# A change to a kernel

A Trainium2 kernel in raw Bass. Each change is traced through the code before it is run; then its result is given, and at the end why.

## The inputs

From the reference program:

~~~python
D_MODEL = 1024
BATCH = 1
SEQ = 256
DEPTH = 1
DEC_BATCH = 8
DEC_SEQ = 1
PAST_LEN = 2048
PAGE_SIZE = 128
D_RNN = D_MODEL
RNN_HEADS = 16
RNN_BLOCK = D_RNN // RNN_HEADS
CONV_W = 4
RG_C = 8.0
SSD_EXPAND = 2
D_INNER = SSD_EXPAND * D_MODEL
SSD_HEAD_DIM = 64
SSD_HEADS = D_INNER // SSD_HEAD_DIM
SSD_GROUPS = 4
HEADS_PER_GROUP = SSD_HEADS // SSD_GROUPS
D_STATE = 128
SSD_CONV_DIM = D_INNER + 2 * SSD_GROUPS * D_STATE
CHUNK = 128
N_EXPERTS = 32
TOP_K = 4
D_EXPERT = D_MODEL
SWIGLU_LIMIT = 7.0
SWIGLU_ALPHA = 1.702
EXPERT_BLOCK = 128
EPS = 1e-6
IN_SPLITS = (D_RNN,
             2 * D_RNN,
             2 * D_RNN + D_INNER,
             2 * D_RNN + D_INNER + SSD_CONV_DIM,
             2 * D_RNN + D_INNER + SSD_CONV_DIM + SSD_HEADS,
             2 * D_RNN + D_INNER + SSD_CONV_DIM + SSD_HEADS + D_MODEL)
N_IN = IN_SPLITS[-1] + D_MODEL
kernel_name = 'hybrid_rglru_ssd_moe_step'
~~~

The reference program's inputs, by name, type and shape:

~~~text
x_prompt: float32 [1, 256, 1024]
x_sample: float32 [8, 1, 1024]
state_lru_conv: float32 [1, 8, 3, 1024]
state_lru_h: float32 [1, 8, 1024]
state_ssd_conv: float32 [1, 8, 3, 3072]
state_ssd: float32 [1, 8, 32, 64, 128]
norm_mix: float32 [1, 1024]
w_in: float32 [1, 1024, 9248]
conv_lru_w: float32 [1, 4, 1024]
conv_lru_b: float32 [1, 1024]
w_rg: float32 [1, 16, 64, 64]
b_rg: float32 [1, 16, 64]
w_ig: float32 [1, 16, 64, 64]
b_ig: float32 [1, 16, 64]
lam: float32 [1, 1024]
w_proj_a: float32 [1, 1024, 1024]
conv_ssd_w: float32 [1, 4, 3072]
conv_ssd_b: float32 [1, 3072]
dt_bias: float32 [1, 32]
a_log: float32 [1, 32]
d_skip: float32 [1, 32]
ssd_norm: float32 [1, 2048]
w_proj_b: float32 [1, 2048, 1024]
w_out: float32 [1, 1024, 1024]
norm_ffn: float32 [1, 1024]
w_router: float32 [1, 1024, 32]
b_router: float32 [1, 32]
w_gate_up: float32 [1, 32, 1024, 2048]
b_gate_up: float32 [1, 32, 2048]
w_down: float32 [1, 32, 1024, 1024]
b_down: float32 [1, 32, 1024]
norm_final: float32 [1024]
~~~

## The kernel

This version passes the check below. Parts that the changes do not touch are left out, as marked.

~~~python
from contextlib import ExitStack
import concourse.bass as bass
from concourse import mybir
from concourse.alu_op_type import AluOpType as ALU
ACT = mybir.ActivationFunctionType
F32 = mybir.dt.float32
U32 = mybir.dt.uint32
I32 = mybir.dt.int32
AXX = mybir.AxisListType.X
P = 128
D = 1024
KT = D // P
TP = 256
TS = 8
# ... lines 15 to 20 left out
HEADS, HD, GROUPS, NS = 32, 64, 4, 128
HPG = HEADS // GROUPS
E, TOPK, SLOTS = 32, 4, 64
# ... lines 24 to 32 left out
FILLED = sum(map(len, FILL))
SLOT = 2048
# ... lines 35 to 39 left out
QUAD = 4 * SLOTS
# ... lines 41 to 44 left out
def build(nc, a):
    with ExitStack() as ctx:
        def sb(name, shape, dt=F32):
            return ctx.enter_context(nc.sbuf_tensor(name, shape, dt))
        def sem(name):
            return ctx.enter_context(nc.semaphore(name))
        ring = sb("ring", [P, NSLOT * SLOT])
        pc_t = sb("plain_conv", [P, (NPLAIN + NCONV) * NT])
        plain_t, conv_t = pc_t[:, 0:NPLAIN * NT], pc_t[:, NPLAIN * NT:(NPLAIN + NCONV) * NT]
        xT_t = sb("xT", [P, KT * NT])
        exn_t = sb("exn", [P, SLOT + KT * NT])
        ex_t, xnT_t = exn_t[:, 0:SLOT], exn_t[:, SLOT:SLOT + KT * NT]
        ident = sb("ident", [P, P])
        ones = sb("ones", [P, P])
        before = sb("before", [P, P])
        cmask = sb("cmask", [P, P])
        slot_no = sb("slot_no", [P, (MAXP + 1) * SLOTS])
        cvec = sb("cvec", [P, CW + 1, NCONV])
        vec = sb("vec", [P, 88])
        rstd_t = sb("rstd", [P, 4 * NT])
# ... lines 65 to 70 stand in the diff
        ex = ex_t[0:HEADS, 0:P].rearrange("p (h c) -> p h c", c=P // HEADS)
        stream = [ring[:, s * SLOT:(s + 1) * SLOT] for s in range(NSLOT)]
        wide = [ring[:, s * WIDE:(s + 1) * WIDE] for s in range(6)]
        wide += [exn_t[:, 0:WIDE], pc_t[:, NPLAIN * NT - SLOT:NPLAIN * NT + SLOT]]
        A0 = 4 * SLOT
        def arena(start, size):
            return ring[:, A0 + start:A0 + start + size]
        cin = arena(0, NCONV * CIN).rearrange("p (t n) -> p t n", n=CIN)
        T0 = NCONV * CIN
        x_sq = [arena(T0, D), arena(T0 + D, D), arena(T0 + 2 * D, D)]
        x_diag = arena(T0 + 3 * D, 3 * P).rearrange("p (t n) -> p t n", n=P)
        rows_c = arena(T0 + 3 * D + 3 * P, P)
        ssq0, rms0 = small[:, 136:139], small[:, 140:143]
# ... lines 84 to 93 left out
        lt = [small[:, 8 * i:8 * i + 8] for i in range(5)]
        h0T = small[:, 64:128].rearrange("p (t b) -> p t b", b=TS)
        dsk = small[:, 128:130]
# ... lines 97 to 108 left out
        tok = small[:, 384:512].rearrange("p (w h) -> p w h", w=4)
        last = small[:, 512:576].rearrange("p (c h) -> p c h", c=2)
        wdec = small[:, 576:672].rearrange("p (w h) -> p w h", w=3)
        tmp_s = small[:, 192:384]
# ... lines 113 to 126 left out
        x_s = small[:, 256:384].rearrange("p (l b) -> p l b", b=TS)
        xds = small[:, 256:384].rearrange("p (t b) -> p t b", b=TS)
        ys = small[:, 0:128].rearrange("p (t b) -> p t b", b=TS)
# ... lines 130 to 133 left out
        pick = plain_t[:, 6656:6656 + 3 * QUAD].rearrange("p (t w s) -> p t w s", t=3, w=4)
        u_tok = conv_t[:, SLOT:SLOT + 3 * D].rearrange("p (t d) -> p t d", t=3)
        rows_out = u_tok
# ... lines 137 to 151 left out
        slot_of = scratch(3, E + 2)
# ... lines 153 to 164 left out
        def xt_at(u, c, n):
            return xt_halves[u][c // 4][:, QUAD * (c % 4):QUAD * (c % 4) + n]
        w_router = plain_t[:, 3 * D:3 * D + KT * E].rearrange("p (k e) -> p k e", k=KT)
        b_router = small[:, 672:704]
        n_ffn_x = small[:, 704:712]
        column_of = small[:, 712:728].rearrange("p (g c) -> p g c", g=GROUPS)
        eps_col = small[:, 728:729]
        row_of = arena(6144, GROUPS * P).rearrange("p (g c) -> p g c", g=GROUPS)[0:GROUPS]
        y_rms = rstd[0:GROUPS, 0, :]
        ROWS = (P, P, TS)
# ... lines 175 to 178 left out
        ps = [ctx.enter_context(nc.psum_tensor(f"bank{i}", [P, 512], F32)) for i in range(8)]
# ... lines 180 to 200 left out
                nc.tensor.wait_ge(emptied[who], nth[prev] + 1)
            return bank(name)
        def take_bank(eng, name):
            eng.wait_ge(filled, index[name] + 1)
            return bank(name)
        names = """a_ready scale_ready y_half y_half_copied ac_stored acc2_emptied acc_emptied acc_ready bc_stored bias_loaded cdec_exp
            cdec_ready comb_emptied comb_filled consts_set conv_done conv_step da_exp dec_exp dec_in diag_ready
            dskip_loaded dskip_spread dt_exp dt_z ex_set fin_filled fin_rms final_loaded half0_landed half1_landed fs_stored0 fs_stored1
            g1_ready ga_ready gated_ready gates_exp gates_in gates_loaded gates_set gates_zeroed gu_emptied h_ready
            ha_ready heads_loaded hist_loaded hist_stored hl_stored ht_filled ht_ready ident_set lam_abs lam_exp
            m_ready mark_ready merged_ready out_ready outer_ready passes_ready pg_filled pg_marked pg_ready pgt_ready
            pick_e_ready pick_ready sum_half rms_ready router_loaded sg_ready silu_done smp_ready sq_sum sqrt_done
# ... lines 213 to 219 stand in the diff
        m_spread, c_spread = [sem(f"m_spread{i}") for i in range(2)], [sem(f"c_spread{i}") for i in range(2)]
        x_loaded = [sem(f"x_loaded{t}") for t in range(3)]
        bc_landed = [sem(f"bc_landed{i}") for i in range(2)]
        w_landed = [sem(f"w_landed{i}") for i in range(MSLOT)]
        p_comb = ps[6:8]
        p_u = [[ps[2], ps[6]], [ps[3], ps[7]], [ps[4], ps[0]]]
        u_junk = [[plain_t[:, o:o + 512] for o in pair] for pair in ((512, 1536), (1024, 2048), (2560, 4608))]
        p_logits, p_rank0, p_rank12, p_total = ps[5], ps[1], ps[2], ps[1]
        p_first = [[ps[3], ps[4]], [ps[5], ps[6]], [ps[2], ps[2]], [ps[3], ps[3]]]
        p_xt, p_y, p_ht, p_pg = ps[0:4], ps[4:6], ps[6], ps[7]
        p_rows = [ps[0:2], ps[2:4], ps[6:8]]
        p_gu = [ps[0:2], ps[2:4]]
# ... lines 232 to 240 left out
        def mm(out, w, x, start, stop):
            return nc.tensor.matmul(out, w, x, start=start, stop=stop)
        block = ctx.enter_context(nc.Block())
        @block.sync
        def _(sp):
# ... lines 246 to 292 left out
            for w, k in ((a["w_proj_a"], KT), (a["w_proj_b"], 2 * KT), (a["w_out"], KT)):
                width = SLOT // k
                wv = w[0].rearrange("(k p) c -> p k c", p=P)
                for c in range(D // width):
# ... lines 297 to 302 left out
                    if k == 2 * KT and c == 4:
                        sp.wait_ge(S["yz_ready"], GROUPS + 1)
# ... lines 305 to 325 left out
            def load_pair(i, r, j, first=0, final=False):
                for c in range(first, CHUNKS):
# ... lines 328 to 335 left out
            load_pair(0, 0, 0, first=MSLOT)
            sp.dma_start(n_final, a["norm_final"].rearrange("(o d) -> o d", o=1).to_broadcast([P, D])).then_inc(S["final_loaded"], 16)
# ... lines 338 to 345 left out
            with sp.If(n_passes > 1):
# ... lines 347 to 360 left out
        def _(pool):
            link = linker(pool, pool_step)
            nc.gpsimd.memset(ones[:, :], 1.0)
            link(nc.gpsimd.memset(ident[:, :], 0.0))
            nc.gpsimd.affine_select(out=ident[:, :], in_=ident[:, :], compare_op=ALU.not_equal, fill=1.0,
# ... lines 366 to 388 left out
            def outer_product(i):
                nc.gpsimd.tensor_tensor(outer[0], bc[0][:, i, 0].unsqueeze(1).to_broadcast([P, 16, NS]),
                                        x_s[:, :, i].unsqueeze(2).to_broadcast([P, 16, NS]), ALU.mult).then_inc(S["outer_ready"], 1)
# ... lines 392 to 397 left out
            def spread(dst, c, g, landed):
                nc.gpsimd.dma_start(dst, ac_dram[HPG * g:HPG * g + HPG, CHUNK * c:CHUNK * c + CHUNK].unsqueeze(0)
                                    .to_broadcast([P, HPG, CHUNK])).then_inc(landed, 16)
            def load_bc(half):
                for g in range(GROUPS):
                    src = bc_dram[4 * half:4 * half + 4, :].rearrange("b (w g n) -> g b w n", w=2, g=GROUPS)[g]
                    nc.gpsimd.dma_start(bc[half][32 * g:32 * g + 32], src.unsqueeze(0).to_broadcast([32, 4, 2, NS])).then_inc(bc_landed[half], 16)
# ... lines 405 to 458 left out
        def _(act):
            act.dma_start(x_rows[:, 1, :], a["x_prompt"][0, P:2 * P, :]).then_inc(x_loaded[1], 16)
            rows = [("conv_ssd_w", 0, 96, "o j (t c) -> (o j t) c"), ("conv_ssd_b", 96, 24, "o (t c) -> (o t) c")]
            for name, r, n, pat in rows:
                act.dma_start(rows_a[r:r + n, :], a[name].rearrange(pat, c=P)).then_inc(S["vec_loaded"], 16)
            rows = [("conv_lru_w", 0, 32, "o j (t c) -> (o j t) c"), ("conv_lru_b", 32, 8, "o (t c) -> (o t) c"),
                    ("norm_ffn", 80, 8, "o (t c) -> (o t) c"), ("norm_mix", 88, 8, "o (t c) -> (o t) c")]
            for name, r, n, pat in rows:
# ... lines 467 to 472 left out
            def take_x(ks):
                for k in ks:
                    b = take_bank(act, f"x{k}")
                    nc.scalar.copy(xT[:, k, :], b[:, 0:NT]).then_inc(emptied["s"], 1)
# ... lines 477 to 480 left out
            def take_tiles(first, end):
                for t in range(first, end):
                    act.wait_ge(S["acc_ready"], t + 1)
                    if t < NCONV:
                        nc.scalar.copy(cin[:, t, HIST:HIST + TP], ps[t % 2][:, 0:TP])
                        nc.scalar.copy(cin[:, t, S_IN + HIST * TS:CIN], ps[t % 2][:, TP:NT]).then_inc(S["acc_emptied"], 1)
                    elif t < NCONV + NPLAIN:
                        to = t - NCONV if t < 56 else (t - 56 + GB if t < 64 else t - 64 + GA)
                        nc.scalar.copy(plain[:, to, :], ps[t % 2][:, 0:NT]).then_inc(S["acc_emptied"], 1)
                    else:
                        nc.scalar.copy(xnT[:, t - NCONV - NPLAIN, :], ps[t % 2][:, 0:NT]).then_inc(S["acc_emptied"], 1)
# ... lines 492 to 507 left out
            for q in range(8):
                b = take_bank(act, f"ho{q}")
                nc.scalar.copy(hist_out[0:35, 512 * q:512 * q + 512], b[0:35, :]).then_inc(emptied["s"], 1)
# ... lines 511 to 518 left out
            for c in range(2):
                b = take_bank(act, f"bt{c}")
                nc.scalar.copy(b_tok[:, c].rearrange("p g n -> p (g n)"), b[:, :]).then_inc(emptied["s"], 1)
            for c in range(2):
                b = take_bank(act, f"cb{c}")
                nc.scalar.copy(cb[:, c].rearrange("p g n -> p (g n)"), b[:, :]).then_inc(emptied["s"], 1)
            for w in range(2):
                b = take_bank(act, f"bc{w}")
                nc.scalar.copy(bc_rows[0:TS, 512 * w:512 * w + 512], b[0:TS, :]).then_inc(emptied["s"], 1)
# ... lines 528 to 551 left out
            for q in range(2):
                b = take_bank(act, f"hl{q}")
                nc.scalar.copy(h_out_t[0:9, 512 * q:512 * q + 512], b[0:9, :]).then_inc(emptied["s"], 1)
# ... lines 555 to 557 left out
            for g in range(GROUPS):
# ... lines 559 to 561 left out
                nc.scalar.copy(s0T[:, 512 * g:512 * g + 512], b[:, :]).then_inc(emptied["s"], 1)
# ... lines 563 to 565 left out
                nc.scalar.copy(fin_st[:, g % 2].rearrange("p t n -> p (t n)"), b[:, :]).then_inc(emptied["s"], 1)
# ... lines 567 to 603 left out
            first = 48 + FILLED
            take_tiles(first, first + 2)
            outer_product(4)
            take_tiles(first + 2, first + 3)
            act.wait_ge(bc_landed[1], 64)
            outer_product(5)
            take_tiles(first + 3, first + 5)
            outer_product(6)
            take_tiles(first + 5, first + 7)
            outer_product(7)
            take_tiles(first + 7, first + 8)
            act.wait_ge(S["acc_emptied"], 56)
            nc.scalar.activation(plain[:, Z:Z + 16, :], plain[:, Z:Z + 16, :], ACT.Silu).then_inc(S["z_silu"], 1)
            take_tiles(first + 8, first + 9)
            def square_gated(tiles, cols, n):
                act.wait_ge(S["yz_ready"], n)
                nc.scalar.activation(plain[:, Z + tiles[0]:Z + tiles[1], cols], yT[:, tiles[0]:tiles[1], cols], ACT.Square).then_inc(S["ysq_ready"], 1)
            for g in range(GROUPS):
                square_gated((4 * g, 4 * g + 4), slice(0, TP), g + 1)
                if g % 2:
                    take_tiles(first + 9 + g // 2, first + 10 + g // 2)
            take_tiles(first + 11, 74)
            square_gated((0, 16), slice(TP, NT), GROUPS + 1)
# ... lines 627 to 635 left out
            act.dma_start(b_router, a["b_router"].to_broadcast([P, E])).then_inc(S["router_loaded"], 16)
# ... lines 637 to 640 left out
            def square_u(t, h):
                act.wait_ge(S["u_filled"], 3 * h + t + 1)
                nc.scalar.activation(u_junk[t][h][0:ROWS[t], :], p_u[t][h][0:ROWS[t], :], ACT.Square,
                                     accum_out=ssq_h[0:ROWS[t], t, h:h + 1]).then_inc(S["usq_ready"], 1)
            def root_u(t):
                act.wait_ge(S["part_ready"], t + 1)
                act.wait_ge(S["usq_ready"], 4 + t)
                nc.scalar.activation(ssq[0:ROWS[t], t:t + 1], ssq_h[0:ROWS[t], t, 1:2], ACT.Sqrt, bias=ssq_p[0:ROWS[t], t:t + 1],
# ... lines 649 to 654 left out
            for h in range(2):
                for t, n in enumerate(ROWS):
                    act.wait_ge(S["rstd_ready"], t + 1)
                    nc.scalar.activation(u_tok[0:n, t, 512 * h:512 * h + 512], p_u[t][h][0:n, :], ACT.Copy,
                                         scale=rstd_u[0:n, t:t + 1]).then_inc(S["u_taken"], 1)
            def take_xt(g, u, b, banks, split=False):
                act.wait_ge(S["xt_filled"], 4 * g + b + 1)
                for c in (2 * b, 2 * b + 1):
                    o = 0 if split else QUAD * (c % 2)
                    ins = nc.scalar.activation(xt_at(u, c, QUAD), banks[c % 2][:, o:o + QUAD], ACT.Copy, scale=n_ffn_x[:, c:c + 1])
# ... lines 665 to 668 left out
            def take_hidden(m, w):
                act.wait_ge(S["ht_filled"], m + 1)
                nc.scalar.copy(ht[:, w].rearrange("p c s -> p (c s)"), p_ht[:, :]).then_inc(S["ht_ready"], 1)
            def take_gathered(g, u, b):
                take_xt(g, u, b, [p_xt[b % 2]] * 2)
            act.wait_ge(S["nffx_loaded"], 16)
            for b in range(2):
                take_xt(0, 0, b, p_first[b], True)
            act.wait_ge(S["gates_in"], 3)
            for t, n in enumerate(ROWS):
                ins = nc.scalar.activation(gates[0:n, t, :], gates[0:n, t, :], ACT.Exp)
            ins.then_inc(S["gates_exp"], 1)
            act.wait_ge(S["comb_emptied"], 2)
            act.wait_ge(S["bias_loaded"], 80)
            nc.scalar.copy(y_out[:, 0:1], y_out[:, 0:1]).then_inc(S["y_copied"], 1)
            act.wait_ge(S["passes_ready"], 1)
            n_passes = act.value_load(passes[0:1, 0:1], min_val=1, max_val=MAXP)
            def take_pair(p, quad, u, r, final=False, first=False):
                i = PAIRS * p + 2 * quad + r
                g = QUADS * p + quad + 1
                if first:
                    take_xt(g - 1, u, 2, p_first[2])
                    with act.If(p < 1):
# ... lines 692 to 697 stand in the diff
                nc.scalar.copy(pgt, p_pg[:, 0:NT]).then_inc(S["pgt_ready"], 1)
                squash(2 * i + 1)
                if not (final and r):
                    if not final:
                        take_gathered(g, 1 - u, 2 * r)
                    take_hidden(2 * i + 1, 1)
                    if not final:
                        take_gathered(g, 1 - u, 2 * r + 1)
                    act.wait_ge(S["w_used"], CHUNKS * i + CHUNKS)
                    for h in range(2):
                        ins = nc.scalar.copy(y_out[:, 512 * h:512 * h + 512], p_y[h][:, :])
                    ins.then_inc(S["y_copied"], 1)
# ... lines 710 to 713 left out
                nc.scalar.copy(y_out[:, 0:512], p_y[0][:, :]).then_inc(S["y_half_copied"], 1)
            with act.Fori(0, n_passes) as p:
                with act.If(p > 0):
                    for b in range(2):
                        take_xt(QUADS * p, 0, b, p_first[b], True)
                take_pair(p, 0, 0, 0, first=True)
# ... lines 720 to 726 left out
            def square_rows(t, h):
                n = ROWS[t]
# ... lines 729 to 731 left out
            def root_rows(t):
                n = ROWS[t]
# ... lines 734 to 746 left out
        def _(pe):
            pe.wait_ge(S["ident_set"], 1)
            def turn(out, src, k):
                return nc.tensor.transpose(out, src, ident[0:k, 0:k])
            def keep_clock(n):
                for _ in range(n):
                    mm(ps[1][:, 0:P], ident[:, :], ident[:, :], True, True)
# ... lines 754 to 756 left out
            def turn_x(ks):
                for k in ks:
                    b = open_bank(f"x{k}")
                    for t, n in enumerate(ROWS):
# ... lines 761 to 769 left out
            for t, n in enumerate(ROWS):
                pe.wait_ge(S["x_diag"], t + 1)
                ins = mm(b[:, P * t:P * t + n], ones[0:n, :], x_diag[0:n, t, 0:n], True, True)
# ... lines 773 to 775 left out
            def in_tile(g, t):
# ... lines 777 to 779 left out
                first = isinstance(g, int) and g == t == 0
                if not first:
                    pe.wait_ge(S["acc_emptied"], 8 * g + t - 1)
                for k in range(KT):
                    w = stream[slot][:, 256 * k + P * m:256 * k + P * m + P]
                    if first:
                        pe.wait_ge(S["xn_ready"], k + 1)
                    ins = mm(ps[m][:, 0:NT], w, xnT[:, k, :], k == 0, k == KT - 1)
# ... lines 788 to 813 left out
            for k in range(KT):
                ins = mm(b[0:HEADS, 0:NT], wdt[:, k, :], xnT[:, k, :], k == 0, k == KT - 1)
# ... lines 816 to 821 left out
            mm(b[:, 128:192], ones[0:HEADS, :], diag, True, True).then_inc(filled, 1)
# ... lines 823 to 840 left out
            for c in range(2):
                b = open_bank(f"cb{c}")
                for g in range(GROUPS):
                    w = slice(CHUNK * c, CHUNK * c + CHUNK)
                    ins = mm(b[:, P * g:P * g + P], conv[:, BT + g, w], conv[:, CT + g, w], True, True)
# ... lines 846 to 849 left out
            mm(b[:, 0:TS], w, dtT[:, TP:NT], True, True)
            mm(b[:, TS:2 * TS], w, acT[:, TP:NT], True, True).then_inc(filled, 1)
# ... lines 852 to 858 left out
            for t in range(KT):
                for w, n in enumerate(("rg", "ig")):
                    b = open_bank(f"{n}{t}")
                    mm(b[:, 0:NT], gw[:, w, t, :], conv[:, LX + t, :], True, True).then_inc(filled, 1)
# ... lines 863 to 869 left out
            for g in range(GROUPS):
# ... lines 871 to 873 left out
                mm(b[:, :], b_tok[:, 0, g, :], xw[g % 2][:, 0].rearrange("p h q -> p (h q)"), True, True).then_inc(filled, 1)
                b = open_bank(f"fs{g}")
                for j in range(4):
                    for c in range(2):
                        ins = mm(b[:, P * j:P * j + P], xw[g % 2][:, 1 + c, 2 * j:2 * j + 2, :].rearrange("p h q -> p (h q)"),
                                 b_tok[:, c, g, :], c == 0, c == 1)
                ins.then_inc(filled, 1)
            def ssd(c):
                for g in range(GROUPS):
# ... lines 883 to 889 left out
                    for h in range(HPG):
                        out = b[64 * (h % 2):64 * (h % 2) + 64, P * (h // 2):P * (h // 2) + P]
                        ins = mm(out, xd[:, c, HPG * g + h, :], m_dec[i % 2][:, h, :], True, c == 0)
                        if c == 1:
                            ins = mm(out, s0T[:, HD * (HPG * g + h):HD * (HPG * g + h) + HD], c_dec[g % 2][:, h, :], False, True)
# ... lines 895 to 899 left out
            def project(g0, k_tiles, x_of, tiles0, first=0, end=8, ready=None):
                per = 16 // k_tiles
                for t in range(first, end):
                    c, m = t // per, t % per
                    s, n = c % 4, tiles0 + t
                    if m == 0:
                        pe.wait_ge(landed[s], 16 * (g0 + c // 4) + 16)
                    if n < 10:
                        pe.wait_ge(S["acc_emptied"], 72 + n - 1)
                    else:
                        pe.wait_ge(S["acc2_emptied"], n - 9)
                    for k in range(k_tiles):
                        if t == 0 and ready:
                            pe.wait_ge(*ready(k))
                        width = SLOT // k_tiles
                        w = stream[s][:, width * k + P * m:width * k + P * m + P]
                        ins = mm(ps[n % 2][:, 0:NT], w, x_of(k), k == 0, k == k_tiles - 1)
# ... lines 917 to 930 stand in the diff
                mm(b[:, 0:NT], row_of[:, g, :], y_rms, True, True).then_inc(filled, 1)
            project(10, 16, lambda k: yT[:, k, :], 8, ready=lambda k: (emptied["v"], nth[f"gb{k // 4}"] + 1) if k % 4 == 3 else (S["y_final"], 3 * (k // 4) + k % 4 + 1))
            def add_zeros(start, stop):
                return mm(p_logits[:, 0:3 * E], cmask[0:1, :], cmask[0:1, 0:3 * E], start, stop)
            def logits_step(k):
                pe.wait_ge(S["acc2_emptied"], KT + k + 1)
                for t, n in enumerate(ROWS):
                    mm(p_logits[0:n, E * t:E * t + E], xT[:, k, P * t:P * t + n], w_router[:, k, :], False, False)
                if k == KT - 1:
                    add_zeros(False, True).then_inc(S["logits_filled"], 1)
            def turn_u(t, h, js):
                n = ROWS[t]
                for j in js:
# ... lines 944 to 946 left out
            def keep_busy(bank, n):
                for _ in range(n):
                    mm(bank[:, 256:256 + P], ident[:, :], ident[:, :], True, True)
# ... lines 950 to 969 left out
            mm(p_rank0[:, 0:E], before[:, :], mark[:, 0, :], True, True).then_inc(S["rank0_filled"], 1)
            pe.wait_ge(S["bias_loaded"], 80)
            pe.wait_ge(S["comb_emptied"], 2)
            pe.wait_ge(S["u_taken"], 2)
            keep_busy(p_first[0][0], 4)
            pe.wait_ge(S["mark_ready"], 2)
            mm(p_rank12[:, 0:E], ones[:, :], mark[:, 0, :], True, False)
            mm(p_rank12[:, 0:E], before[:, :], mark[:, 1, :], False, True)
            mm(p_rank12[0:TS, E:2 * E], ones[:, 0:TS], mark[:, 0, :], True, False)
            mm(p_rank12[0:TS, E:2 * E], ones[:, 0:TS], mark[:, 1, :], False, False)
            mm(p_rank12[0:TS, E:2 * E], before[0:TS, 0:TS], mark[0:TS, 2, :], False, True).then_inc(S["rank12_filled"], 1)
            pe.wait_ge(S["rank0_taken"], 1)
            mm(p_total[:, 0:E], ones[:, :], mark[:, 0, :], True, False).then_inc(S["fin_filled"], 5)
# ... lines 983 to 997 stand in the diff
            for t in range(3):
                pe.wait_ge(S["pick0_ready"], t + 1)
                for c in range(4):
                    first_part(c, t)
            pe.wait_ge(S["passes_ready"], 1)
            n_passes = pe.value_load(passes[0:1, 0:1], min_val=1, max_val=MAXP)
            pe.wait_ge(S["u_taken"], 6)
            def turn_hidden(m):
                pe.wait_ge(S["ha_ready"], m + 1)
                cols = ha.rearrange("p (i s) -> p s i", s=4)
                for c in range(4):
                    ins = turn(p_ht[:, P * c:P * c + P], cols[:, c, :], P)
                ins.then_inc(S["ht_filled"], 1)
            def combine(i, c):
                pe.wait_ge(S["comb_emptied"], KT * i + c + 1)
                mm(p_comb[c % 2][:, 0:NT], y_out[:, P * c:P * c + P], pgt, True, True).then_inc(S["comb_filled"], 1)
            def turn_rest(t):
                n = ROWS[t]
                for h in range(2):
                    for c in range(4):
                        mm(p_rows[t][h][0:n, P * c:P * c + P], xT[:, 4 * h + c, P * t:P * t + n], ident[:, :], c == 0, False)
            def add_last(t, h):
                n = ROWS[t]
                mm(p_rows[t][h][0:n, :], pgt[:, P * t:P * t + n], y_out[:, 512 * h:512 * h + 512], False, True).then_inc(S["fin_filled"], 1)
            def pair(p, quad, u, r, final=False, first=False):
# ... lines 1023 to 1033 left out
                def bias(x):
                    for n in range(4):
                        mm(p_gu[x][n // 2][SLOTS * (n % 2):SLOTS * (n % 2) + SLOTS, :],
                           pick_e[E * n:E * n + E, x, :], e_bias[E * n:E * n + E, :], True, False)
                def gate_up(x, kk):
                    w = arrived(4 * x + kk)
                    for k in (2 * kk, 2 * kk + 1):
                        for n in range(4):
                            o = 2 * D * (k % 2) + 512 * n
                            ins = mm(p_gu[x][n // 2][SLOTS * (n % 2):SLOTS * (n % 2) + SLOTS, :],
                                     xt_at(u, k, QUAD)[:, PAIR * r + SLOTS * x:PAIR * r + SLOTS * x + SLOTS],
# ... lines 1045 to 1054 left out
                def down_part(w, x, kk, c, h):
                    return mm(p_y[h][SLOTS * x:SLOTS * x + SLOTS, :], ht[:, x, c, SLOTS * kk:SLOTS * kk + SLOTS],
# ... lines 1057 to 1080 left out
                if not first:
                    pe.wait_ge(S["xt_ready"], filled_by_now)
                bias(0)
                for kk in range(4):
                    if first:
                        pe.wait_ge(S["xt_ready"], 4 * g + kk + 1)
                    gate_up(0, kk)
                    if first and kk < 2:
                        for c in (4 + 2 * kk, 5 + 2 * kk):
                            gather(p_first[2 + kk][0], c)
                    if first and kk == 1:
                        with pe.If(p < 1):
                            pe.wait_ge(S["gates_set"], 3)
# ... lines 1094 to 1102 stand in the diff
                    elif kk >= 2:
                        for c in range(3 * kk - 6, 3 * kk - 3):
                            combine(i, c)
                bias(1)
                for kk in range(4):
                    gate_up(1, kk)
                    if first and kk == 0:
                        combine(i, 6)
                        combine(i, 7)
                    if kk == 1:
                        pe.wait_ge(S["comb_emptied"], KT * i + KT + 2)
                        turn_hidden(2 * i)
                    if kk == 2:
                        pe.wait_ge(S["pg_ready"], i + 1)
                        for t, n in enumerate(ROWS):
                            ins = turn(p_pg[:, P * t:P * t + n], pg[0:n, t].rearrange("p w s -> p (w s)"), n)
                        ins.then_inc(S["pg_filled"], 1)
# ... lines 1120 to 1130 stand in the diff
                    turn_hidden(2 * i + 1)
                    pe.wait_ge(S["gu_emptied"], 2 * i + 2)
                    turn_rest(1)
                else:
                    pe.wait_ge(S["ht_ready"], 2 * i + 1)
                    turn_hidden(2 * i + 1)
                pe.wait_ge(S["ht_ready"], 2 * i + 2)
                if final and r:
                    pe.wait_ge(S["pgt_ready"], i + 2)
                    turn_rest(2)
                down(0)
                if final and r:
                    down_last()
                else:
                    down(1)
            with pe.Fori(0, n_passes) as p:
                with pe.If(p > 0):
# ... lines 1148 to 1152 left out
                pair(p, 0, 0, 0, first=True)
                pair(p, 0, 0, 1)
                with pe.Fori(0, QUADS // 2 - 1) as q:
                    for u in range(2):
                        for r in range(ROUND):
                            pair(p, 2 * q + 1 + u, 1 - u, r)
                for r in range(ROUND):
                    pair(p, QUADS - 1, 1, r, True)
        @block.vector
        def _(dve):
            link = linker(dve, dve_step)
            V = nc.vector
            def done(name, ins):
                ins.then_inc(S[name], 1)
            V.memset(cin[:, :, 0:HIST], 0.0)
# ... lines 1168 to 1174 stand in the diff
            dve.wait_ge(x_loaded[2], 16)
            link(V.tensor_tensor_reduce(x_sq[2][0:TS, :], x_rows[0:TS, 2, :], x_rows[0:TS, 2, :], 1.0, 0.0, ALU.mult, ALU.add,
                                        ssq0[0:TS, 2:3]))
            dve.wait_ge(S["sq0_ready"], 1)
            done("x_var", V.tensor_scalar(rms0, ssq0, 1.0 / D, EPS, ALU.mult, ALU.add))
            dve.wait_ge(S["rms_ready"], 1)
            link(V.reciprocal(rms0, rms0))
            for t in range(3):
                done("x_diag", V.tensor_scalar(x_diag[:, t, :], ident[:, :], rms0[:, t:t + 1], None, ALU.mult))
            b = take_bank(dve, "vec")
            done("vec_set", V.tensor_copy(vec[:, 0:56], b[:, 168:224]))
            V.tensor_copy(cvec[:, :, 0:24], b[:, 0:120].rearrange("p (j t) -> p j t", j=5))
            V.tensor_copy(cvec[:, :, 24:32], b[:, 128:168].rearrange("p (j t) -> p j t", j=5)).then_inc(emptied["v"], 1)
# ... lines 1188 to 1196 left out
            done("dskip_spread", V.tensor_copy(rows_c[0:16, :].rearrange("t (h j) -> t h j", h=2),
                                               dsk[0:16, :].unsqueeze(2).to_broadcast([16, 2, HD])))
# ... lines 1199 to 1212 left out
            done("ex_set", V.tensor_copy(ex, ident[0:HEADS, 0:HEADS].unsqueeze(2).to_broadcast([HEADS, HEADS, P // HEADS])))
# ... lines 1214 to 1237 left out
            def convolve_samples(t0, n):
                o = conv[:, t0:t0 + n, TP:NT]
                tmp = tmp_s[:, 0:n * TS].rearrange("p (t b) -> p t b", b=TS)
                def tap(j):
                    return cvec[:, j, t0:t0 + n].unsqueeze(2).to_broadcast([P, n, TS])
# ... lines 1243 to 1261 left out
            for c in range(2):
                w = slice(CHUNK * c, CHUNK * c + CHUNK)
                link(V.tensor_tensor_scan(acT[:, w], ones[0:HEADS, 0:CHUNK], daT[:, w], 0.0, ALU.mult, ALU.add))
            link(V.tensor_copy(acT[:, TP:NT], daT[:, TP:NT]))
            for c in range(2):
                last_c = CHUNK * c + CHUNK - 1
                ins = V.tensor_scalar(diag[:, HEADS * c:HEADS * c + HEADS], ident[0:HEADS, 0:HEADS], acT[:, last_c:last_c + 1], None, ALU.mult)
# ... lines 1269 to 1281 left out
            for c in range(2):
                for g in range(GROUPS):
                    b = take_bank(dve, f"xs{c}{g}")
                    hs = slice(HPG * g, HPG * g + HPG)
                    V.tensor_tensor(xd[:, c, hs, :], b[:, :].rearrange("p (h q) -> p h q", q=HD),
                                    tok[:, c, hs].unsqueeze(2).to_broadcast([P, HPG, HD]), ALU.mult).then_inc(emptied["v"], 1)
# ... lines 1288 to 1292 left out
            done("smp_ready", V.tensor_tensor(x_s, x_s, dt_s.unsqueeze(1).to_broadcast([P, 16, TS]), ALU.mult))
# ... lines 1294 to 1324 left out
            for g in range(GROUPS):
                hs = slice(HPG * g, HPG * g + HPG)
                if g > 1:
                    dve.wait_ge(filled, index[f"fs{g - 2}"] + 1)
                for w, c in ((0, 0), (1, 0), (2, 1)):
                    ins = V.tensor_tensor(xw[g % 2][:, w], xd[:, c, hs, :], wdec[:, w, hs].unsqueeze(2).to_broadcast([P, HPG, HD]), ALU.mult)
                done("xw_ready", ins)
            def ssd(c):
# ... lines 1333 to 1341 left out
                for g in range(GROUPS):
                    i = GROUPS * c + g
                    if c == 1:
                        dve.wait_ge(S["cdec_exp"], g + 1)
                        cw = conv[:, CT + g, CHUNK:TP].unsqueeze(1).to_broadcast([P, HPG, CHUNK])
# ... lines 1347 to 1349 left out
                        dve.wait_ge(emptied["s"], nth["cb1"] + 1)
                    done("m_ready", V.tensor_tensor(m_dec[i % 2], m_dec[i % 2], cb[:, c, g, :].unsqueeze(1).to_broadcast([P, HPG, CHUNK]), ALU.mult))
                    if g + 1 < GROUPS:
                        differences(g + 1)
                    if i == 4:
                        step_state(1)
                    b = take_bank(dve, f"y{c}{g}")
                    for j in range(4):
                        t = 4 * g + j
                        w = slice(CHUNK * c, CHUNK * c + CHUNK)
                        ins = V.scalar_tensor_tensor(out=yT[:, t, w], in0=conv[:, XS + t, w], scalar=dskip[:, t:t + 1],
                                                     in1=b[:, P * j:P * j + P], op0=ALU.mult, op1=ALU.add)
                    ins.then_inc(emptied["v"], 1)
# ... lines 1363 to 1369 stand in the diff
            def gate_tiles(tiles, cols):
                w = slice(*tiles)
                done("yz_ready", V.tensor_tensor(yT[:, w, cols], yT[:, w, cols], plain[:, Z + tiles[0]:Z + tiles[1], cols], ALU.mult))
            def sum_group(g):
                t = Z + 4 * g
                dve.wait_ge(S["ysq_ready"], g + 1)
                done("ypair_ready", V.tensor_tensor(plain[:, t:t + 2, 0:TP], plain[:, t:t + 2, 0:TP], plain[:, t + 2:t + 4, 0:TP], ALU.add))
                dve.wait_ge(S["ypair_ready"], g + 1)
                done("ysum_ready", V.tensor_tensor(rstd[:, g, 0:TP], plain[:, t, 0:TP], plain[:, t + 1, 0:TP], ALU.add))
            for g in range(GROUPS):
                gate_tiles((4 * g, 4 * g + 4), slice(0, TP))
            dve.wait_ge(S["ys_out"], 16)
            for g in range(GROUPS):
                sum_group(g)
            dve.wait_ge(S["ys_back"], 16)
            link(V.tensor_tensor(xds, xs_s, dskip.unsqueeze(2).to_broadcast([P, 16, TS]), ALU.mult))
            link(V.tensor_tensor(yT[:, :, TP:NT], xds, ys, ALU.add))
            gate_tiles((0, 16), slice(TP, NT))
            dve.wait_ge(S["ysq_ready"], GROUPS + 1)
            done("ysum_ready", V.tensor_reduce(rstd[:, :, TP:NT], plain[:, Z:Z + 16, TP:NT].rearrange("p (g t) n -> p g n t", g=GROUPS), AXX, ALU.add))
            dve.wait_ge(S["yz_ready"], GROUPS + 1)
            dve.wait_ge(emptied["s"], nth["gn"] + 1)
            done("yr_ready", V.reciprocal(y_rms, y_rms))
# ... lines 1393 to 1408 left out
            def pick_tokens(p, quad):
                ins = V.tensor_tensor(pick, slot_no[:, bass.ds(SLOTS * p, SLOTS)].unsqueeze(1).unsqueeze(1).to_broadcast([P, 3, 4, SLOTS]),
                                      slot_of[:, :, bass.ds(4 * quad, 4)].unsqueeze(3).to_broadcast([P, 3, 4, SLOTS]), ALU.is_equal)
                done("pick_ready", ins)
            def pick_experts(j):
                done("pick_e_ready", V.tensor_copy(pick_e, one_of[:, bass.ds(2 * j, 2)].unsqueeze(2).to_broadcast([P, 2, SLOTS])))
# ... lines 1415 to 1417 left out
            done("wr_scaled", V.tensor_tensor(w_router, w_router, n_ffn.unsqueeze(2).to_broadcast([P, KT, E]), ALU.mult))
            V.memset(slot_of, 0.0)
            V.memset(top_i, 0)
            V.memset(gates_e, 0.0)
            V.tensor_tensor(one_of[:, 0:E], ident[:, 0:E], ident[:, E:2 * E], ALU.add)
            V.tensor_tensor(tmp_e, ident[:, 2 * E:3 * E], ident[:, 3 * E:4 * E], ALU.add)
# ... lines 1424 to 1429 left out
            for t in range(KT):
                dve.wait_ge(S["acc_ready"], 88 + t + 1)
                V.tensor_tensor(xT[:, t, :], xT[:, t, :], ps[t % 2][:, 0:NT], ALU.add).then_inc(S["acc2_emptied"], 1)
                if t == KT - 2:
                    for w, n in enumerate(ROWS):
                        dve.wait_ge(S["usq_ready"], w + 1)
                        done("part_ready", V.tensor_scalar(ssq_p[0:n, w:w + 1], ssq_h[0:n, w, 0:1], 1.0 / D, EPS, ALU.mult, ALU.add))
            def token_logits(t):
                n = ROWS[t]
# ... lines 1439 to 1445 left out
            def mark_tokens(t0, n):
                w = slice(t0, t0 + n)
                link(V.tensor_copy(top_f[:, w, :], top_i[:, w, 0:TOPK]))
                link(V.tensor_tensor(hot[:, w], e_no[:, :].unsqueeze(1).unsqueeze(1).to_broadcast([P, n, TOPK, E]),
                                     top_f[:, w, :].unsqueeze(3).to_broadcast([P, n, TOPK, E]), ALU.is_equal))
                done("mark_ready", V.tensor_reduce(mark[:, w, :], hot[:, w].rearrange("p t k e -> p t e k"), AXX, ALU.add))
            def place_tokens(t, rank):
                n = ROWS[t]
                return V.scalar_tensor_tensor(out=slot_of[0:n, t, 0:E], in0=rank, scalar=1.0, in1=mark[0:n, t, :], op0=ALU.add, op1=ALU.mult)
            def pick_first(t):
                done("pick0_ready", V.tensor_tensor(pick[:, t], slot_no[:, 0:SLOTS].unsqueeze(1).to_broadcast([P, 4, SLOTS]),
                                                    slot_of[:, t, 0:4].unsqueeze(2).to_broadcast([P, 4, SLOTS]), ALU.is_equal))
# ... lines 1458 to 1474 left out
            link(V.tensor_reduce(most, p_total[:, 0:E], AXX, ALU.max))
            link(V.tensor_scalar(steps_f, slot_no[:, 0:MAXP * SLOTS:SLOTS], most, None, ALU.is_le))
            link(V.tensor_reduce(passes_f, steps_f, AXX, ALU.add))
            done("passes_ready", V.tensor_copy(passes, passes_f))
            for t, n in enumerate(ROWS):
                done("gates_in", V.tensor_scalar(gates[0:n, t, :], logits[0:n, t, :], top[0:n, t, 0:1], None, ALU.subtract))
            dve.wait_ge(S["gates_exp"], 1)
            for t, n in enumerate(ROWS):
                ins = V.tensor_tensor_reduce(tmp_g[0:n, t, :], gates[0:n, t, :], mark[0:n, t, :], 1.0, 0.0, ALU.mult, ALU.add, gate_sum[0:n, t:t + 1])
            link(ins)
            for t, n in enumerate(ROWS):
                ins = V.reciprocal(gate_sum[0:n, t:t + 1], gate_sum[0:n, t:t + 1])
# ... lines 1487 to 1492 stand in the diff
            def swiglu(i, x):
                m = 2 * i + x
                dve.wait_ge(S["w_used"], CHUNKS * i + 4 * (x + 1))
                V.tensor_scalar(g1, p_gu[x][0][:, :], 7.0, None, ALU.min).then_inc(S["g1_ready"], 1)
                V.tensor_scalar(u1, p_gu[x][1][:, :], 7.0, -7.0, ALU.min, ALU.max).then_inc(S["gu_emptied"], 1)
                dve.wait_ge(S["gu_emptied"], m + 1)
                V.scalar_tensor_tensor(out=u1, in0=u1, scalar=1.0, in1=g1, op0=ALU.add, op1=ALU.mult).then_inc(S["ug_ready"], 1)
                dve.wait_ge(S["ug_ready"], m + 1)
                dve.wait_ge(S["sg_ready"], m + 1)
                V.tensor_tensor(ha, u1, sg, ALU.mult).then_inc(S["ha_ready"], 1)
            n_passes = dve.value_load(passes[0:1, 0:1], min_val=1, max_val=MAXP)
            with dve.Fori(0, n_passes) as p:
                def work(quad, r, final=False):
                    j = ROUND * quad + r
# ... lines 1507 to 1512 stand in the diff
                                                      slot_of[:, :, bass.ds(2 * j, 2)].unsqueeze(3).to_broadcast([P, 3, 2, SLOTS]), ALU.is_equal))
                    dve.wait_ge(S["pg_marked"], i + 1)
                    done("pg_ready", V.tensor_tensor(pg, pg, gates_e[:, :, bass.ds(2 * j, 2)].unsqueeze(3).to_broadcast([P, 3, 2, SLOTS]), ALU.mult))
                    for c in range(KT):
                        accumulate(i, c)
                    swiglu(i, 0)
                    swiglu(i, 1)
                    pick_experts(0 if final and r else j + 1)
                    if final and r:
                        dve.wait_ge(S["w_used"], CHUNKS * i + CHUNKS)
                        done("y_copied", V.tensor_copy(y_out[:, 512:D], p_y[1][:, :]))
                with dve.Fori(0, QUADS - 1) as q:
# ... lines 1525 to 1528 left out
            def half_sum(t):
                n = ROWS[t]
                dve.wait_ge(S["sq_sum"], (1, 2, 5)[t])
                done("sum_half", V.tensor_scalar(ssq_p[0:n, t:t + 1], ssq_h[0:n, t, 0:1], 1.0 / D, EPS, ALU.mult, ALU.add))
            def scale_rows(t):
                n = ROWS[t]
# ... lines 1535 to 1537 left out
                for h in range(2):
                    w = slice(512 * h, 512 * h + 512)
# ... lines 1540 to 1571 left out
~~~

## The check

Each version is built for the chip and then run in the instruction-level simulator with its race detector on. The run must end, and the outputs must be finite and agree with the reference within bounds. A version can fail by a data race, a semaphore race, a deadlock, NaN or inf, wrong values, a read of memory that it has not written, or a refusal by the build. The simulator fills memory that was never written with NaN and refuses most reads of bytes that still belong to an earlier tile.

## Change 1, to the kernel above

~~~diff
--- before.py
+++ after.py
@@ -65,6 +65,7 @@
         small = sb("small", [P, 736])
         e_no = sb("e_no", [P, E])
         hv = sb("hv", [HEADS, 64])
+        repeat = sb("repeat", [TS, P])
         plain = plain_t[:, :].rearrange("p (t n) -> p t n", n=NT)
         conv = conv_t[:, :].rearrange("p (t n) -> p t n", n=NT)
         xT, xnT = (v[:, :].rearrange("p (k n) -> p k n", n=NT) for v in (xT_t, xnT_t))
@@ -213,7 +214,7 @@
             sq0_ready ssq0_set st_done u_ready u_filled u_taken usq_ready part_ready urms_ready rstd_ready ug_ready vec_loaded vec_set w_used wdec_exp wdec_in wr_scaled logits_filled rank0_filled rank0_taken rank12_filled total_filled
             pick0_ready nffx_loaded
             x_var x_diag xs_back xs_out xn_ready xt_filled xt_ready xw_ready y_copied y_final y_step y_stored ys_back ys_out
-            ysq_ready ysum_ready ypair_ready columns_set rows_set yr_ready yz_ready z_silu""".split()
+            ysq_ready ysum_ready ypair_ready spread_set rep_filled rep_taken slots_taken yr_ready yz_ready z_silu""".split()
         S = {name: sem(name) for name in names}
         st_loaded, st_stored = [sem(f"st_loaded{i}") for i in range(4)], [sem(f"st_stored{i}") for i in range(4)]
         place = [(2, 1), (0, 1), (1, 1), (0, 2), (2, 2), (3, 1), (1, 2), (0, 3)]
@@ -692,6 +693,10 @@
                         act.wait_ge(S["pg_filled"], 1)
                         nc.scalar.copy(pgt[0:E, :], p_pg[0:E, 0:NT]).then_inc(S["pgt_ready"], 1)
                     take_xt(g - 1, u, 3, p_first[3])
+                    with act.If(p < 1):
+                        act.wait_ge(S["rep_filled"], 1)
+                        for h in range(2):
+                            nc.scalar.copy(u_tok[:, 2, 512 * h:512 * h + 512], p_y[h][:, :]).then_inc(S["rep_taken"], 1)
                 squash(2 * i)
                 take_hidden(2 * i, 0)
                 act.wait_ge(S["pg_filled"], i + 2)
@@ -917,14 +922,14 @@
                     ins.then_inc(S["acc_ready"], 1)
             pe.wait_ge(S["gated_ready"], 1)
             project(9, KT, lambda k: plain[:, GATE + k, :], 0, 0, 5)
-            pe.wait_ge(S["columns_set"], 1)
+            pe.wait_ge(S["spread_set"], 1)
             b = open_bank("gn")
             pe.wait_ge(S["ysum_ready"], GROUPS + 1)
             for g in range(GROUPS):
                 ins = mm(b[0:GROUPS, 0:NT], column_of[:, g, :], rstd[:, g, :], g == 0, g == GROUPS - 1)
             ins.then_inc(filled, 1)
             project(9, KT, lambda k: plain[:, GATE + k, :], 0, 5, 8)
-            pe.wait_ge(S["rows_set"], 1)
+            pe.wait_ge(S["spread_set"], 2)
             pe.wait_ge(S["yr_ready"], 1)
             for g in range(GROUPS):
                 b = open_bank(f"gb{g}")
@@ -983,15 +988,29 @@
             mm(p_total[:, 0:E], ones[:, :], mark[:, 1, :], False, False)
             mm(p_total[:, 0:E], ones[0:TS, :], mark[0:TS, 2, :], False, True).then_inc(S["total_filled"], 1)
             u_cols = u_tok.rearrange("p t (k i s) -> p t k s i", i=P, s=2)
-            def gather_part(out, c, t):
-                return mm(out, u_cols[0:ROWS[t], t, c // 2, c % 2, :], pick[0:ROWS[t], t].rearrange("p w s -> p (w s)"), t == 0, t == 2)
+            def gather_part(out, c, t, start, stop, row=0):
+                rows = slice(row, row + TS) if t == 2 else slice(0, P)
+                return mm(out, u_cols[rows, t, c // 2, c % 2, :], pick[rows, t].rearrange("p w s -> p (w s)"), start, stop)
             def gather(out, c):
                 for t in range(3):
-                    ins = gather_part(out[:, QUAD * (c % 2):QUAD * (c % 2) + QUAD], c, t)
+                    ins = gather_part(out[:, QUAD * (c % 2):QUAD * (c % 2) + QUAD], c, t, t == 0, t == 2)
                 if c % 2:
                     ins.then_inc(S["xt_filled"], 1)
+            def gather_samples(c0):
+                for c in (c0, c0 + 2):
+                    gather_part(p_xt[c % 4 // 2][:, QUAD * (c % 2):QUAD * (c % 2) + QUAD], c, 2, True, False, 32 * (c % 4))
+            def gather_prompt(c):
+                for t in range(2):
+                    ins = gather_part(p_xt[c % 4 // 2][:, QUAD * (c % 2):QUAD * (c % 2) + QUAD], c, t, False, t == 1)
+                if c % 2:
+                    ins.then_inc(S["xt_filled"], 1)
+            def repeat_samples():
+                mm(p_pg[:, 320:320 + E], repeat[:, :], slot_of[0:TS, 2, 0:E], True, True)
+                for h in range(2):
+                    ins = mm(p_y[h][:, :], repeat[:, :], u_tok[0:TS, 2, 512 * h:512 * h + 512], True, True)
+                ins.then_inc(S["rep_filled"], 1)
             def first_part(c, t):
-                ins = gather_part(p_first[c // 2][c % 2][:, 0:QUAD], c, t)
+                ins = gather_part(p_first[c // 2][c % 2][:, 0:QUAD], c, t, t == 0, t == 2)
                 if t == 2 and c % 2:
                     ins.then_inc(S["xt_filled"], 1)
             pe.wait_ge(S["u_taken"], 4)
@@ -1094,9 +1113,12 @@
                             for t, n in enumerate(ROWS):
                                 ins = turn(p_pg[0:E, P * t:P * t + n], gates_e[0:n, t, :], n)
                             ins.then_inc(S["pg_filled"], 1)
+                            repeat_samples()
                     if kk == (2 if first else 0):
                         pe.wait_ge(S["y_copied"], i + 1)
                         pe.wait_ge(S["pgt_ready"], i + 1)
+                        if first:
+                            pe.wait_ge(S["slots_taken"], 1)
                     if not first:
                         combine(i, 2 * kk)
                         combine(i, 2 * kk + 1)
@@ -1120,11 +1142,16 @@
                 pe.wait_ge(S["gu_emptied"], 2 * i + 1)
                 if not final:
                     pe.wait_ge(S["pick_ready"], g + 1)
-                    for c in range(3):
-                        gather(p_xt[c // 2], 4 * r + c)
+                    if first:
+                        pe.wait_ge(S["rep_taken"], 2)
+                    gather_samples(4 * r)
+                    gather_prompt(4 * r)
+                    gather_prompt(4 * r + 2)
+                    gather_samples(4 * r + 1)
+                    gather_prompt(4 * r + 1)
                     pe.wait_ge(S["ht_ready"], 2 * i + 1)
                     turn_hidden(2 * i + 1)
-                    gather(p_xt[1], 4 * r + 3)
+                    gather_prompt(4 * r + 3)
                 elif r:
                     turn_rest(0)
                     pe.wait_ge(S["ht_ready"], 2 * i + 1)
@@ -1168,7 +1195,7 @@
             done("ssq0_set", V.memset(ssq0, 1.0))
             V.memset(eps_col, EPS)
             link(V.memset(column_of, 0.0))
-            done("columns_set", V.memset(small[:, 712:728:GROUPS + 1], 1.0))
+            done("spread_set", V.memset(small[:, 712:728:GROUPS + 1], 1.0))
             dve.wait_ge(S["ssq0_set"], 1)
             dve.wait_ge(x_loaded[0], 16)
             V.tensor_tensor_reduce(x_sq[0], x_rows[:, 0, :], x_rows[:, 0, :], 1.0, 0.0, ALU.mult, ALU.add, ssq0[:, 0:1])
@@ -1363,7 +1390,8 @@
             dve.wait_ge(filled, index["fs3"] + 1)
             ssd(0)
             ssd(1)
-            done("rows_set", V.tensor_copy(row_of, ident[0:GROUPS, 0:GROUPS].unsqueeze(2).to_broadcast([GROUPS, GROUPS, P])))
+            V.tensor_copy(repeat.rearrange("p (r q) -> p r q", q=TS), ident[0:TS, 0:TS].unsqueeze(1).to_broadcast([TS, P // TS, TS]))
+            done("spread_set", V.tensor_copy(row_of, ident[0:GROUPS, 0:GROUPS].unsqueeze(2).to_broadcast([GROUPS, GROUPS, P])))
             for i in range(2, TS):
                 step_state(i)
             dve.wait_ge(S["z_silu"], 1)
@@ -1487,6 +1515,8 @@
             link(ins)
             for t, n in enumerate(ROWS):
                 done("gates_set", V.tensor_scalar(gates_e[0:n, t, :], tmp_g[0:n, t, :], gate_sum[0:n, t:t + 1], None, ALU.mult))
+            dve.wait_ge(S["rep_filled"], 1)
+            done("slots_taken", V.tensor_copy(slot_of[:, 2, 0:E], p_pg[:, 320:320 + E]))
             def accumulate(i, c):
                 dve.wait_ge(S["comb_filled"], KT * i + c + 1)
                 done("comb_emptied", V.tensor_tensor(xT[:, c, :], xT[:, c, :], p_comb[c % 2][:, 0:NT], ALU.add))
@@ -1507,6 +1537,7 @@
                     i = PAIRS * p + j
                     if r == 0:
                         dve.wait_ge(S["xt_filled"], 4 * (QUADS * p + quad) + 4)
+                        dve.wait_ge(S["slots_taken"], 1)
                         pick_tokens(p + 1 if final else p, 0 if final else quad + 1)
                     dve.wait_ge(S["pg_filled"], i + 1)
                     done("pg_marked", V.tensor_tensor(pg, slot_no[:, bass.ds(SLOTS * p, SLOTS)].unsqueeze(1).unsqueeze(1).to_broadcast([P, 3, 2, SLOTS]),
~~~

### Trace

1. The hunks, in order.
- New SBUF tensor `repeat`, `[TS, P]` fp32.
- Semaphores: `columns_set` and `rows_set` give way to `spread_set`; `rep_filled`, `rep_taken`, `slots_taken` are new.
- ScalarE, pass 0: waits `rep_filled`, copies `p_y[h]` (`ps[4]`, `ps[5]`) into `u_tok[:, 2]`.
- TensorE: waits become `spread_set` 1 and 2.
- TensorE: `gather_part` takes flags and `row`; new `gather_samples`, `gather_prompt` (into `p_xt[0]`, `p_xt[1]`), `repeat_samples` (into `p_pg[:, 320:352]`, `p_y`).
- TensorE: `repeat_samples()` after the `pg_filled` transposes; a `slots_taken` wait in the first pair.
- TensorE: the gathers are reordered, behind a `rep_taken` wait.
- VectorE: the `column_of` memset increments `spread_set`.
- VectorE: fills `repeat`; the `row_of` copy increments `spread_set`.
- VectorE: waits `rep_filled`, copies `p_pg[:, 320:352]` into `slot_of[:, 2, 0:E]`.
- VectorE: waits `slots_taken` before `pick_tokens`.

2. Space and names. `repeat` adds 128 × 4 = 512 bytes a partition. `NSLOT` and `NT` are defined in lines left out, so the total cannot be formed. Two semaphores go and four come, a net gain of two. The printed uses of the old names are all renamed.

3. `spread_set`. Can different increments meet one wait? Both come from VectorE, whose queue is strict FIFO, the first near its start and the second after `ssd(1)`. Value 1 belongs to the `column_of` memset and value 2 to the `row_of` copy. The `repeat` copy carries no increment of its own. It stands directly before the `row_of` copy on that queue, and TensorE reads `repeat` only after `pe.wait_ge(S["spread_set"], 2)`. The two copies write different bytes. Whether the earlier write counts as complete through the later increment is a lesser doubt, noted and kept.

4. Contents of the repeat. `repeat[p, 8r+q] = ident[p, q]`, so output row m of the matmul is source row m mod 8. Rows 0:8, 32:40, 64:72 and 96:104 all hold the eight samples. Contraction is 8 and the outputs are 32 and 512 columns, each within a bank. `slot_of[0:TS, 2]` comes from `place_tokens`, earlier on VectorE than `gates_set` 3, which TensorE waits for. `u_tok[0:TS, 2]` is covered by `pe.wait_ge(S["u_taken"], 6)`. The extra rows of `pick[:, 2]` are read only at those four starts, and `pg` is turned with `pg[0:n, t]`, n = 8. Shapes and values agree.

5. Flags in the steady gather, r = 0 (r = 1 repeats this with c + 4):
- `gather_samples(0)`: c = 0 to `ps[0][:, 0:256]`, row 0, start; c = 2 to `ps[1][:, 0:256]`, row 64, start.
- `gather_prompt(0)` and `gather_prompt(2)` add and stop.
- `gather_samples(1)`: c = 1 to `ps[0][:, 256:512]`, row 32; c = 3 to `ps[1][:, 256:512]`, row 96.
- `gather_prompt(1)` increments `xt_filled`; after `turn_hidden`, `gather_prompt(3)` increments it again.

Does a start clear an open group? The Trainium skill, "PSUM — Partial Sum Buffer", states that a first matmul clears the bits of its bank and leaves the data. The c = 1 and c = 3 starts come after the c = 0 and c = 2 groups have closed. Adjacent row-tile matmuls go to different banks. Two increments per pair remain, bank 0 first, matching `take_gathered` at b = 2r and 2r + 1. The sums come out right.

6. Deadlock among the new waits? TensorE raises `rep_filled` at kk = 1 of the first pair after `gates_set` 3, which VectorE posts before its own `rep_filled` wait. VectorE then posts `slots_taken` = 1, needed by TensorE at kk = 2. ScalarE reaches its `rep_filled` wait after `take_xt(..., 3, ...)`, whose fill was issued in the gather just ahead, and posts `rep_taken` = 2. On p ≥ 1 the values 1, 2 and 1 already stand. No cycle forms.

7. Banks `ps[4]` and `ps[5]`. `repeat_samples` overwrites them; who read them last? `p_first[0] = [ps[3], ps[4]]` and `p_first[1] = [ps[5], ps[6]]`, emptied by `take_xt` for b = 0, 1. TensorE has passed `xt_ready` at `4 * g + kk + 1` = 1 and 2 by kk = 1. The VectorE reads of `p_logits` precede `gates_set`. The later `down` writes into `p_y` follow `pe.wait_ge(S["rep_taken"], 2)`. ScalarE overwrites `u_tok[:, 2]` after `rep_filled`, which rides on the last matmul reading it, and matmuls complete in program order. These banks are guarded.

8. Bank `ps[7]`, which is `p_pg` and also `p_comb[1]`. On pass 0 TensorE issues:
- three `turn(p_pg[0:E, ...])`, then `ins.then_inc(S["pg_filled"], 1)`: `pg_filled` = 1;
- with no wait between, `mm(p_pg[:, 320:320 + E], repeat[:, :], ...)`, writing partitions 0 to 127 of `ps[7]`.

ScalarE has `act.wait_ge(S["pg_filled"], 1)` and then `nc.scalar.copy(pgt[0:E, :], p_pg[0:E, 0:NT])`, a read of quadrant 0 of `ps[7]`. Is that read ordered against the new write? It is released by the transpose, one instruction before the matmul, so it is not behind the write. The write is not behind it either: TensorE first waits on `pgt_ready` at kk == 2, after `repeat_samples()`. The three transposes fill columns up to 2 × 128 + 8 = 264, so the columns 0:264 and 320:352 are disjoint. The same PSUM page states that any two engines on one bank and quadrant collide, at disjoint columns too, reads against reads included. The pair is unordered and in one bank and quadrant.

9. The second access to that bank. VectorE reads `p_pg[:, 320:320 + E]` after `rep_filled`, which orders it behind the write. Is it ordered against the ScalarE copy of `p_pg[0:E, 0:NT]`? VectorE does not wait on `pgt_ready`, and ScalarE does not wait on `slots_taken`. ScalarE must first finish `take_xt(g - 1, u, 2, p_first[2])`, so its copy may well fall beside the VectorE read. This is a second unordered pair on quadrant 0. The later `combine(i, 1)` write into `ps[7]` follows both `pgt_ready` and `slots_taken`, and is safe.

10. `slot_of[:, 2]`. The VectorE write follows the TensorE read through `rep_filled`. The read in `pick_tokens` follows `dve.wait_ge(S["slots_taken"], 1)`, and the `pg_marked` read at r = 0 comes after that wait as well. The prologue of later passes (lines 1148 to 1152) is left out; a gather at row 0 still finds the samples there.

11. Weighing. Values, flags, counts and liveness hold. The build could refuse for space or for an operand starting at partition 96, but no printed line shows either, and the Trainium skill, "TensorE: Matmul & The Clock Gate", lists 96 among the tile positions. The missing order on `ps[7]` is in the printed lines and arises on pass 0, which every run executes: first the TensorE write against the ScalarE read, then the VectorE read against it. The remaining doubt is whether disjoint columns are reported when the two do not overlap in time. The forecast is a PSUM bank conflict on `ps[7]`, reported as a data race.

Verdict before the run: it fails with a data race (chance of passing: 27 in 100).

### Result

The version failed with a data race.

~~~text
PsumBankConflict: PSUM bank conflict (core 0): Activation READ(bank7) and the earlier PE WRITE(bank7) both use PSUM bank 7, partitions 0-31, and nothing orders them: the earlier instruction is PE instruction #1302 and engine Activation is only synchronized with PE instructions through #1301.
Prior Instruction I-3551 :  PE Matmult out=[dt.float32@bank7_set+320:[[512, 128], [1, 32]]] in=[dt.float32@plain_conv_set+17126:[[19008, 8], [1, 32]], dt.float32@repeat_set:[[128, 8], [1, 128]]] start_tensor_calc=True stop_tensor_calc=True tile_size=(32, 128) tile_position=(0, 0) 
Current Instruction I-1562 : ACT TensorCopy wait:S[pg_filled]>=1 out=[dt.float32@rstd_set+384:[[1056, 32], [1, 264]]] in=[dt.float32@bank7_set:[[512, 32], [1, 264]]]  update:S[pgt_ready]++1
~~~

## Trying a fix

Step 8 found it: PE #1302 is the Matmult into `bank7_set+320`, Activation's TensorCopy reads bank 7 knowing only PE #1301. `repeat_samples()` needs a wait for `pgt_ready` 1 before it; through `rep_filled` that also orders step 9's VectorE read, which a later wait would leave open.

~~~diff
--- before.py
+++ after.py
@@ -1114,4 +1114,5 @@
                                 ins = turn(p_pg[0:E, P * t:P * t + n], gates_e[0:n, t, :], n)
                             ins.then_inc(S["pg_filled"], 1)
+                            pe.wait_ge(S["pgt_ready"], 1)
                             repeat_samples()
                     if kk == (2 if first else 0):
~~~

The write to `ps[7]` now follows the ScalarE copy, and the VectorE read follows both. ScalarE needs only `pg_filled` 1 and the `take_xt` for b = 2, whose gather is issued at kk = 0, so no cycle forms. No count changes. What remains is a fault hidden behind the first: an overlap of the enlarged `u_tok[:, 2]` write with a left-out alias. Passing is likelier. Chance of passing: 85 in 100.

The patched version failed with a data race.

~~~text
PsumBankConflict: PSUM bank conflict (core 0): PE WRITE(bank0) and the earlier PE WRITE(bank0) both use PSUM bank 0, partitions 0-31, and nothing orders them: the earlier instruction is PE instruction #1372 and engine PE is only synchronized with PE instructions through #1340. PSUM collision: two Tensor Engine matmuls from different row tiles (stationary operands at SBUF partitions 0 and 32, tiling mode 32x128) write the same PSUM bank quadrant (partitions 0-127 and 0-127) without ordering. The PE array runs different row tiles of one tiling mode concurrently; on trn2 this is NRT error 1004 (PSUM_COLLISION) at 4 or more fp32 columns per matmul and silently wrong sums at 1-2 columns. Order the two with a semaphore wait, or put them on different banks. (neuron-cc's scheduler fences such pairs, in a pass concourse does not run; Tile serializes the accesses to each PSUM bank.)
[cut]
~~~

### A second try, on top of the first

The run shows the first fault gone: bank 7 is no longer named, and one that it hid shows. The message, cut at its end, names two PE writes to bank 0 from row tiles 0 and 32, mode 32x128; the earlier is PE #1372, and PE knows its own work only through #1340. `gather_samples(4 * r)` writes c = 0 to `p_xt[0]` from row 0; `gather_samples(4 * r + 1)` writes c = 1 to the same bank from row 32. The row `32 * (c % 4)` sets this off. The prompt matmuls between them are no wait, so step 5's adjacency argument fell short. Bank 1 has the same slip, rows 64 and 96. A repair must keep one row tile per bank: `64 * (c % 4 // 2)` does, needs no wait, and each call still pairs two row tiles.

~~~diff
--- before.py
+++ after.py
@@ -999,5 +999,5 @@
             def gather_samples(c0):
                 for c in (c0, c0 + 2):
-                    gather_part(p_xt[c % 4 // 2][:, QUAD * (c % 2):QUAD * (c % 2) + QUAD], c, 2, True, False, 32 * (c % 4))
+                    gather_part(p_xt[c % 4 // 2][:, QUAD * (c % 2):QUAD * (c % 2) + QUAD], c, 2, True, False, 64 * (c % 4 // 2))
             def gather_prompt(c):
                 for t in range(2):
~~~

Bank 0 now takes samples only from row 0 and bank 1 only from row 64, in both calls and for both values of r. Rows 64:72 hold the same eight samples, so values stand. `bias` uses other rows in these banks, but with 64 output partitions and behind `gu_emptied` or `xt_ready`. No count or space changes. A further hidden fault, in values or an alias of `u_tok[:, 2]`, is the remaining risk, and the smaller one. Chance of passing: 85 in 100.

The patched version passed the check.

The run confirms that both faults are gone in the simulator; the patched version was not run on a chip. The patch cures them. It gives up `repeat_samples()` overlapping the `pgt` copy and reading rows 32 and 96. "must keep one row tile per bank" is too strong: a wait between the two `gather_samples` calls for the first call's writes, with an increment added for it, would serve. "`bias` uses other rows" is false for n = 0 and 2, which use rows 0 and 64. The count in the `xt_ready` wait before `bias(0)`, `filled_by_now`, is set in left-out lines, so that part of the try rests on them.

## Why change 1 failed

The Trainium skill, "PSUM — Partial Sum Buffer", decides both. Two engines on one bank and quadrant need an order whatever the columns; before the change the `pgt_ready` wait at `kk == 2` gave it, `combine` being the next printed write. Different row tiles of one tiling mode may not write one bank and quadrant at once, and queue order does not prevent it. On a chip an overlap raises `PSUM_COLLISION` and can give the reader wrong data (not run).

The trace in hindsight. Step 8 decided the first result, with 264 and 320:352 correct. Step 5 missed the second fault: adjacent row-tile matmuls do go to different banks, but it did not compare the row tiles of successive writes to one bank. Its "The sums come out right" therefore did not follow, nor did step 11's statement that values hold. The results settle that the checker reports disjoint columns of one bank, and that the build accepts the space. In the patched version the values read at row 64 passed; the gathers do not read those at rows 32 and 96. The pair of step 9 was not reported. The `repeat` doubt of step 3 closes for the simulator only. Step 4 rested on the left-out call of `place_tokens`. Step 7 took TensorE's `g` as 0 and placed the `p_logits` reads from left-out lines.

To carry over. When a new matmul is placed in unused columns of a PSUM bank, find every other engine's read or write of that bank and quadrant, first the read that the preceding increment releases, and check that waits order each against the new write. Disjoint columns in one bank and quadrant give no protection. When matmuls start at different rows, check also that writes from different row tiles of one tiling mode to one bank and quadrant are ordered by a wait or an explicit drain.
